# A change to a kernel

A Trainium2 kernel in raw Bass. Each change is traced through the code before it is run; then its result is given, and at the end why.

## The inputs

From the reference program:

~~~python
D_MODEL = 1024
BATCH = 1
SEQ = 256
DEPTH = 2
DEC_BATCH = 8
DEC_SEQ = 1
PAST_LEN = 256
PAGE_SIZE = 128
D_MIX = D_MODEL
HEAD_DIM = 64
GROUP_W = D_MIX // 4
C_A = GROUP_W
CONV_A_W = 31
H_B = GROUP_W // HEAD_DIM
DV_B = HEAD_DIM
DK_B = HEAD_DIM // 2
GLA_RANK = 16
GLA_TAU = 16.0
GLA_CHUNK = 64
C_C = GROUP_W
CONV_C_W = 3
H_D = GROUP_W // HEAD_DIM
DH_D = HEAD_DIM
Q_BLOCK = 128
FORGET_BIAS_INIT = 3.0
D_FF = ((8 * D_MODEL // 3 + 127) // 128) * 128
EPS = 1e-6
NEG_INF = -1e30
OFF_A = 0
N_A = 2 * C_A
OFF_B = OFF_A + N_A
N_B = 2 * H_B * DK_B + 2 * H_B * DV_B + GLA_RANK
OFF_C = OFF_B + N_B
N_C = 3 * C_C
OFF_D = OFF_C + N_C
N_D = 3 * H_D * DH_D + H_D
N_IN = OFF_D + N_D
kernel_name = 'hymba_style_conformer_gla_shortconv_fox_decoder_step'
F32 = jnp.float32
~~~

The reference program's inputs, by name, type and shape:

~~~text
x_prompt: float32 [1, 256, 1024]
x_sample: float32 [8, 1, 1024]
state_conv_a: float32 [2, 8, 30, 256]
state_gla: float32 [2, 8, 4, 32, 64]
state_conv_c: float32 [2, 8, 2, 256]
cache_k: float32 [2, 20, 128, 4, 64]
cache_v: float32 [2, 20, 128, 4, 64]
cache_logf: float32 [2, 20, 128, 4]
page_table: int32 [8, 2]
ffn1_pre_g: float32 [2, 1024]
ffn1_post_g: float32 [2, 1024]
ffn1_w_gate: float32 [2, 1024, 2816]
ffn1_w_up: float32 [2, 1024, 2816]
ffn1_w_down: float32 [2, 2816, 1024]
mix_pre_g: float32 [2, 1024]
mix_post_g: float32 [2, 1024]
w_in: float32 [2, 1024, 2836]
w_out: float32 [2, 1024, 1024]
a_conv_w: float32 [2, 31, 256]
a_conv_b: float32 [2, 256]
a_ln_g: float32 [2, 256]
a_ln_b: float32 [2, 256]
b_gate_w2: float32 [2, 16, 128]
b_gate_b: float32 [2, 128]
b_out_norm_g: float32 [2, 256]
c_conv_w: float32 [2, 3, 256]
d_forget_b: float32 [2, 4]
ffn2_pre_g: float32 [2, 1024]
ffn2_post_g: float32 [2, 1024]
ffn2_w_gate: float32 [2, 1024, 2816]
ffn2_w_up: float32 [2, 1024, 2816]
ffn2_w_down: float32 [2, 2816, 1024]
~~~

## The kernel

This version passes the check below. Parts that the changes do not touch are left out, as marked.

~~~python
from contextlib import ExitStack
import concourse.bass as bass
from concourse import mybir
F32 = mybir.dt.float32
F32R = mybir.dt.float32r
I32 = mybir.dt.int32
ALU = mybir.AluOpType
ACT = mybir.ActivationFunctionType
AX = mybir.AxisListType
P = 128
L = 2
D = 1024
TP, TD = 256, 8
NT = TP + TD
KD = D // P
FF = 2816
KF = FF // P
NPOOL, PAGE, NPAGES = 20, 128, 2
EPS = 1e-6
LN_HALF = -0.6931471805599453
TAPS_A, TAPS_C = 31, 3
H = 4
# ... lines 23 to 29 stand in the diff
ORDER = list(PHASES)
# ... lines 31 to 34 left out
PAR = {}
# ... lines 36 to 38 left out
    PAR[_n] = _at
    _at += _w
NPAR = _at
# ... lines 42 to 59 stand in the diff
    with ExitStack() as ctx:
        def sb(name, shape, dt=F32, scope=ctx):
            return scope.enter_context(nc.sbuf_tensor(name, shape, dt))
# ... lines 63 to 66 left out
        ymix = yg
# ... lines 68 to 71 left out
        par = sb("par", [P, NPAR])
        gain0 = sb("gain0", [P, KD])
        con = sb("con", [P, NCON])
        biases = sb("biases", [P, 3])
        rs_y = sb("rs_y", [P, NT])
        rs_h = sb("rs_h", [P, NT])
        ln_t = sb("ln_t", [P, NT])
        y_acc = sb("y_acc", [P, NT])
        h_acc = sb("h_acc", [P, NT])
# ... lines 81 to 90 left out
        proj = sb("proj", [P, 24, NT])
# ... lines 92 to 96 left out
        o_rs = lvf[:, 2 * NT:4 * NT].rearrange("p (a b) -> p a b", a=2)
# ... lines 98 to 101 left out
            scores = sb("scores", [P, 512], F32, scope)
# ... lines 103 to 108 stand in the diff
        kdt = sb("kdt", [P, 2, P])
        state = sb("state", [P, H, H * DV])
        v_diag = state[:, :, :].rearrange("p a (b v) -> p (a b) v", v=DV)
        st_tmp = sb("st_tmp", [P, TD, DV])
        sg = sb("sg", [P, 2, NT])
        a_pad = sb("a_pad", [P, 2, TAPS_A - 1 + TP])
# ... lines 115 to 122 left out
        a_dec = sb("a_dec", [P, 2, TD, TAPS_A])
# ... lines 124 to 129 left out
        d_all = sb("d_all", [P, 2, TP])
# ... lines 131 to 141 stand in the diff
        ub += [quad[:, h * 512:(h + 1) * 512] for h in range(2)]
        mb = [quad[:, h * 512:(h + 1) * 512] for h in range(2, 4)]
        mb += [ctx.enter_context(nc.psum_tensor(f"mb{i}", [P, 512], F32)) for i in range(6, 8)]
        NORM = mb[3][:, 0:NT]
        fox_bank = (mb[0], mb[1], ub[2], ub[3])
        S = {n: ctx.enter_context(nc.semaphore(n)) for n in per}
# ... lines 148 to 152 left out
        def sig(name, times=1, n=1):
            tally[name] = tally.get(name, 0) + n * times
            return S[name], n
        def at(l, name, k):
            assert not isinstance(k, int) or k + INIT.get(name, 0) > 0, (name, k)
            return S[name], l * per[name] + k + INIT.get(name, 0)
        def const(name, cols, part=P):
            return con[0:part, CON[name]:CON[name] + cols]
        ident, ones, blk = const("ident", P), const("ones", P), const("blk", P)
# ... lines 162 to 205 left out
        def multiply_unit(eng, out, slot, x_hi, x_lo, tiles, k0, first, last, reps, ready=None):
# ... lines 207 to 325 left out
        def _(pe):
# ... lines 327 to 366 left out
            def after(l, **counts):
                pe.wait_ge(setup, 16 * 3)
                for name, k in counts.items():
                    pe.wait_ge(*at(l, name, k))
            def rows(i):
# ... lines 372 to 378 stand in the diff
                    k_in, q_in = lv[:, 4 + i % 2, :], q_lv[:, i % 2, :]
                if i >= 1:
                    after(l, b_msk=i)
                for c in range(4):
                    for h in range(H):
                        r, col = slice(DK * h, DK * (h + 1)), h * 512 + c // 2 * CH
                        mm = pe.matmul(quad[rows(c % 2), col:col + CH], k_in[r, c * CH:(c + 1) * CH], q_in[r, c * CH:(c + 1) * CH],
                                       start=True, stop=True)
                mm.then_inc(*sig("b_sc"))
            def transposes(bank, src, name):
                for g in range(2):
                    for j in range(2):
                        mm = pe.transpose(bank[:, (2 * g + j) * P:(2 * g + j + 1) * P], src[:, j, g * P:(g + 1) * P], ident)
                mm.then_inc(*sig(name))
# ... lines 393 to 404 stand in the diff
                after(l, b_vt=1, b_kdt=1, b_msk=7)
                for c in range(4):
                    mm = pe.matmul(ub[2 + c % 2][:, (c // 2) * TP:(c // 2 + 1) * TP], kdt[rows(c % 2), c // 2, :], vtok[rows(c % 2), c // 2, :],
                                   start=True, stop=True)
                mm.then_inc(*sig("b_kv"))
            def gla_outputs(l):
                after(l, b_S=3, b_kvd=1, b_msk=7, b_qe=1)
                for c in (1, 0, 3, 2):
                    for j in range(2):
# ... lines 414 to 416 left out
                        for i in range(2):
                            h = 2 * j + i
# ... lines 419 to 456 stand in the diff
                for h in range(H):
                    out = mb[2][rows(h % 2), h // 2 * TP:(h // 2 + 1) * TP]
                    pe.matmul(out, vtok[:, 0, h * DV:(h + 1) * DV], smT[:, h, 0:TP], start=True, stop=False)
                    mm = pe.matmul(out[:, P:TP], vtok[:, 1, h * DV:(h + 1) * DV], smT[:, h, TP:3 * P], start=False, stop=True)
                mm.then_inc(*sig("d_o"))
            def decode_scores(l, u):
                after(l, d_qd=4, keys_in=256, b_kdt=1)
                for j in range(2):
                    for v in range(4):
                        at_q = (j * TD + 4 * u + v) * 32
                        mm = pe.matmul(mb[3][32 * v:32 * v + 32, 0:TP], qd[:, at_q:at_q + 32],
                                       pages[:, (4 * u + v) * NPAGES:(4 * u + v + 1) * NPAGES, j * P:(j + 1) * P],
                                       start=u == 0 and j == 0, stop=u == 1 and j == 1)
                mm.then_inc(*sig("d_dsc"))
# ... lines 471 to 490 left out
            def decode_gather(l):
                after(l, d_dall=1)
                for j in range(2):
                    for u in range(2):
# ... lines 495 to 516 stand in the diff
                if n == 19:
                    fox_scores(l, 2)
                    fox_scores(l, 3)
# ... lines 520 to 537 stand in the diff
                multiply_first(pe, l, "in", hg_hi, hg_lo, ub, IN_WIDTH, "hg_ready", 0)
                pe.wait_ge(*at(l, "h_acc", 9))
                pe.matmul(NORM, ones, h_acc[:, :], start=True, stop=True).then_inc(*sig("h_sum"))
                for n in range(GROUP, 24):
                    pe.wait_ge(S["split_done"], l * UNITS + PHASES["in"][0] + n + 1 + RING)
                    if n >= 4:
                        pe.wait_ge(*at(l, "proj", {4: 1, 5: 2}.get(n, n - 1)))
# ... lines 545 to 551 stand in the diff
                    if n >= 4:
# ... lines 553 to 560 left out
        def _(act):
# ... lines 562 to 617 left out
            def after(l, **counts):
                for name, k in counts.items():
                    act.wait_ge(*at(l, name, k))
# ... lines 621 to 628 left out
            def level_decays(l, i):
                after(l, b_D=2 * i if i < 7 else 13)
                if i >= 3:
# ... lines 632 to 638 stand in the diff
                    after(l, proj=2)
                    softplus(l, lft[:, :], proj[0:H, FG, :], par[0:H, PAR["bf"]:PAR["bf"] + 1], "d_sp")
# ... lines 641 to 659 stand in the diff
                    act.activation(kdt[:, :, :].rearrange("p a b -> p (a b)"), mb[3][:, 0:TP], ACT.Copy).then_inc(*sig("b_kdt"))
                if n == 14:
# ... lines 662 to 664 left out
                    for j in range(2):
                        for i in range(2):
# ... lines 667 to 673 stand in the diff
                        act.activation(o[:, :, :, c, :].rearrange("p j g t -> p g j t"), mb[c][:, 0:TP].rearrange("p (g j t) -> p g j t", g=2, j=2),
# ... lines 675 to 681 stand in the diff
                    after(l, d_vT=1)
                    act.activation(vtok[:, :, :].rearrange("p a b -> p (a b)"), mb[2][:, :], ACT.Copy).then_inc(*sig("d_vt"))
                if n == 19:
                    after(l, d_dmx=1)
                    act.activation(sd[:, :], sd[:, :], ACT.Exp, bias=dstat[:, 1:2], accum_out=dstat[:, 2:3]).then_inc(*sig("d_dex"))
# ... lines 687 to 728 stand in the diff
# ... lines 729 to 732 left out
                def outp(i, n, reps, lead):
                    round_unit(act, lead, reps)
                    if n == 0:
# ... lines 736 to 742 stand in the diff
# ... lines 743 to 758 left out
        def _(dve):
# ... lines 760 to 797 left out
            def after(l, **counts):
                for name, k in counts.items():
                    dve.wait_ge(*at(l, name, k))
# ... lines 801 to 804 left out
            def level_exponents(l, i):
                if i >= 3:
                    after(l, b_E=i - 2)
                out = lv[:, i % 2, :]
                if i == 7:
                    b, out = (t.rearrange("p (n m) -> p n m", m=CH) for t in (bc[:, 0:TP], out))
                    dve.tensor_tensor(out, b[:, :, CH - 1:CH].to_broadcast([P, TP // CH, CH]), b, ALU.subtract).then_inc(*sig("b_D"))
                    return
                m = LEVELS[i]
                b, out = (t.rearrange("p (n two m) -> p n two m", two=2, m=m) for t in (bc[:, 0:TP], out))
                mid = b[:, :, 0, m - 1:m].to_broadcast([P, TP // (2 * m), m])
                dve.tensor_tensor(out[:, :, 0, :], mid, b[:, :, 0, :], ALU.subtract).then_inc(*sig("b_D"))
                dve.tensor_tensor(out[:, :, 1, :], b[:, :, 1, :], mid, ALU.subtract).then_inc(*sig("b_D"))
            def level_keys(l, i):
                after(l, b_E=i, proj=4)
                if i >= 3:
                    after(l, b_sc=i - 1, b_msk=i - 2)
                dve.tensor_tensor(lv[:, 4 + i % 2, :], proj[:, BK, 0:TP], lv[:, 2 + i % 2, :], ALU.mult).then_inc(*sig("b_kt"))
            def level_mask(l, i):
                if i == 0:
                    after(l, b_sc=1)
                found = quad[:, :].rearrange("p (h x) -> p h x", h=H)[:, :, 0:P].rearrange("p h (g t) -> p g h t", g=2)
                out = scores[:, :].rearrange("p (g h t) -> p g h t", g=2, h=H)
                mask = const("lvm", 7 * CH)[:, i * CH:(i + 1) * CH].unsqueeze(1).unsqueeze(1).to_broadcast([P, 2, H, CH])
                if i == 0:
# ... lines 830 to 847 stand in the diff
                    dve.tensor_tensor_scan(bc[:, 0:TP], const("rst", TP), la[:, 0:TP], 0.0, ALU.mult, ALU.add).then_inc(*sig("b_bc"))
# ... lines 849 to 852 left out
                if n == 8:
                    after(l, d_sp=3, proj=2)
                    log_sigmoid(l, lf[:, :], proj[0:H, FG, :], par[0:H, PAR["bf"]:PAR["bf"] + 1], lft[:, :], "d_lf")
                    after(l, d_lf=2)
# ... lines 857 to 871 stand in the diff
                                          const("hv", H * DV).unsqueeze(1).to_broadcast([P, 2, H * DV]), ALU.mult).then_inc(*sig("b_kvm"))
                    after(l, b_kvm=2)
                    for c in range(1, 4):
                        if c > 1:
                            after(l, b_S=c - 1)
                        dve.scalar_tensor_tensor(state[:, c, :], state[:, c - 1, :], eb[:, (c + 1) * CH - 1:(c + 1) * CH], state[:, c, :],
# ... lines 878 to 888 stand in the diff
# ... lines 889 to 892 left out
                if n == 16:
                    after(l, past=PAST, lfn_in=128)
                    dve.tensor_tensor_scan(tail[:, :], const("ones", TP), lfp[:, :], 0.0, ALU.mult, ALU.add).then_inc(*sig("d_ct"))
                    after(l, d_ct=1)
# ... lines 897 to 908 stand in the diff
# ... lines 909 to 918 left out
                if n == 19:
# ... lines 920 to 922 left out
# ... lines 923 to 941 stand in the diff
                    for b, part in ((0, slice(0, P)), (1, slice(P, 3 * P))):
                        dve.tensor_tensor(sm[:, :, part], sm[:, :, part],
                                          stats[:, 2, b * H:(b + 1) * H].unsqueeze(2).to_broadcast([P, H, P * (b + 1)]), ALU.mult).then_inc(*sig("d_pn"))
                if n == 22:
                    after(l, d_dpn=1, proj=18)
# ... lines 947 to 964 stand in the diff
                    dve.memset(z[:, 0:2], 0.0).then_inc(*sig("c_z1"))
                    dve.tensor_tensor(z[:, 2:], proj[:, CC + 3, 0:TP], proj[:, CX + 3, 0:TP], ALU.mult).then_inc(*sig("c_z1"))
# ... lines 967 to 979 left out
            def rest_mixed(l, first):
                for k in (first, first + 1):
                    dve.wait_ge(*at(l, "ym_hi", k + 1))
                    dve.tensor_tensor(ym_lo[:, k, :], ymix[:, k, :], ym_hi[:, k, :].bitcast(F32), ALU.subtract)\
                       .then_inc(*sig("ym_ready"))
# ... lines 985 to 987 left out
            def mixer(l):
# ... lines 989 to 991 left out
                    dve.tensor_tensor(proj[0:m, n, :], unit_bank(n)[0:m, 0:NT], rs_h[0:m, :], ALU.mult).then_inc(*sig("proj"))
                def inp(i, s, reps, lead):
# ... lines 994 to 1000 stand in the diff
                    mix(l, s)
# ... lines 1002 to 1008 stand in the diff
            dve.memset(biases[:, 0:1], EPS).then_inc(started, 1)
            dve.memset(biases[:, 1:2], LN_HALF).then_inc(started, 1)
# ... lines 1011 to 1026 left out
        def _(pool):
            def output_squares(l, q):
                pool.wait_ge(*at(l, "y_sum", q))
                pool.tensor_tensor(y_acc[:, :], con[:, 0:NT], con[:, 0:NT], ALU.subtract).then_inc(*sig("y_acc"))
# ... lines 1031 to 1033 left out
                    pool.tensor_tensor(y_acc[:, :], y_acc[:, :], y_sq[:, n % 2, :], ALU.add).then_inc(*sig("y_acc"))
            def input_squares(l, q):
                pool.wait_ge(*at(l, "h_sum", q + 1))
                pool.tensor_tensor(h_acc[:, :], con[:, 0:NT], con[:, 0:NT], ALU.subtract).then_inc(*sig("h_acc"))
# ... lines 1038 to 1040 left out
                    pool.tensor_tensor(h_acc[:, :], h_acc[:, :], h_sq[:, k % 2, :], ALU.add).then_inc(*sig("h_acc"))
# ... lines 1042 to 1062 left out
            def after(l, **counts):
                for name, k in counts.items():
                    pool.wait_ge(*at(l, name, k))
            def mix(l, n):
                if n == 0:
                    pool.wait_ge(setup, 16 * 3)
                    pool.wait_ge(S["unit_done"], l * UNITS + PHASES["in"][0] + RING)
# ... lines 1070 to 1091 stand in the diff
                        pool.tensor_tensor(v_diag[:, j * TD:(j + 1) * TD, :], proj[:, BV + j, TP:NT].unsqueeze(2).to_broadcast([P, TD, DV]),
                                           const("lvm", CH).unsqueeze(1).to_broadcast([P, TD, CH]), ALU.mult).then_inc(*sig("b_vx"))
                    pool.tensor_tensor(st[:, :, :], st[:, :, :], eb[:, TP:NT].unsqueeze(2).to_broadcast([P, TD, DV]), ALU.mult).then_inc(*sig("b_sde"))
                    after(l, b_sg=1)
                    pool.tensor_tensor(sg[:, :, :], sg[:, :, :], proj[:, BG:BG + 2, :], ALU.mult).then_inc(*sig("b_gs"))
# ... lines 1097 to 1125 stand in the diff
                after(l, proj=21, b_y=1)
# ... lines 1127 to 1149 left out
            for k in range(KD):
                pool.wait_ge(S["h_sq"], k + 1)
                pool.wait_ge(S["h_acc"], k + 1)
# ... lines 1153 to 1159 stand in the diff
                feed_forward(l, 2)
# ... lines 1161 to 1184 left out
    sb = r["sb"].reshape(L, H, DK, TD, DV).transpose(0, 3, 1, 2, 4)
# ... lines 1186 to 1193 left out
PERS = {
# ... lines 1195 to 1199 left out
    7, "d_sp": 3, "a_sg": 1, "b_sg": 1, "b_vt": 1, "b_kdt": 1, "d_qm": 2, "b_og": 3, "b_osq": 1,
# ... lines 1201 to 1211 stand in the diff
    import numpy as np
    return np.ascontiguousarray(a.reshape(L, k, P, n, P).transpose(0, 3, 2, 1, 4)).reshape(L * n, P, k * P)
def kernel(**inputs):
# ... lines 1215 to 1232 left out
    at = {ALR: off_b + 768, FG: off_d + 768, BQ: off_b, BK: off_b + 128, AV: 0, AV + 1: 128, AG: 256, AG + 1: 384,
          BG: off_b + 512, BG + 1: off_b + 640, BV: off_b + 256, BV + 1: off_b + 384}
# ... lines 1235 to 1244 left out
    par = np.zeros((P, L, NPAR), f32)
# ... lines 1246 to 1254 left out
    put("acb", tiles(g["a_conv_b"]))
# ... lines 1256 to 1265 left out
    def const(name, x):
        con[0:x.shape[0], CON[name]:CON[name] + x.shape[1]] = x
# ... lines 1268 to 1279 left out
    const("hvt", np.concatenate([2 * j + p[:, None] // DV == p[None, :] // DK for j in range(2)], 1).astype(f32))
# ... lines 1281 to 1286 stand in the diff
    x = np.concatenate([g["x_prompt"].reshape(TP, D), g["x_sample"].reshape(TD, D)])
# ... lines 1288 to 1295 left out
~~~

## The check

Each version is built for the chip and then run in the instruction-level simulator with its race detector on. The run must end, and the outputs must be finite and agree with the reference within bounds. A version can fail by a data race, a semaphore race, a deadlock, NaN or inf, wrong values, a read of memory that it has not written, or a refusal by the build. The simulator fills memory that was never written with NaN and refuses most reads of bytes that still belong to an earlier tile. The race detector takes semaphore waits and drains, with what follows from them, as order. Queue order serves between TensorE's matmuls and transposes, except in the row-tile case below; on another engine it does not order a compute instruction's write after an earlier compute instruction's read, whatever the distance. It also counts as data races, when nothing orders them, two engines on one PSUM bank and 32-partition quadrant, reads included; two matmuls from different row tiles of one tiling mode into one bank and quadrant; and two Pool instructions in which different Q7 cores both read or both write the same 16 partitions, the cores being counted from each operand's start partition. A wait on an engine's compute instruction covers its earlier compute instructions. Most reads of SBUF or PSUM bytes last written under another tensor's name are refused, padding included.

## Change 1, to the kernel above

~~~diff
--- before.py
+++ after.py
@@ -23,7 +23,7 @@
 DK, DV, CH = 32, 64, 64
 GLA_TAU = 16.0
 COLS = KD * P
-ALR, FG, BQ, BK, AV, AG, BG, BV, DQ, DKK, DVV, CB, CC, CX = 0, 1, 2, 3, 4, 6, 8, 10, 12, 14, 16, 18, 19, 20
+ALR, FG, BQ, BK, AG, BG, AV, BV, DQ, DKK, DVV, CB, CC, CX = 0, 1, 2, 3, 4, 6, 8, 10, 12, 14, 16, 18, 19, 20
 IN_WIDTH = [16, 4] + [P] * 22
 RING = 4
 PHASES = {"gu0": (0, 44), "dn0": (44, 24), "in": (68, 24), "out": (92, 8), "gu1": (100, 44), "dn1": (144, 24)}
@@ -42,18 +42,16 @@
 CON = {}
 _at = 0
 for _n, _w in (("ident", 128), ("ones", TP), ("blk", 128), ("tri", 3 * P), ("lvm", 7 * CH), ("rst", TP),
-               ("hv", H * DV), ("hvt", 2 * P), ("sel", H * P), ("heads", 2 * P), ("dec", TD), ("own", 2 * H)):
+               ("hv", H * DV), ("hvt", 2 * P), ("sel", H * P), ("heads", 2 * P), ("dec", TD), ("eye", 32), ("own", 2 * H)):
     CON[_n] = _at
     _at += _w
 NCON = _at
 LEVELS = [0, 32, 16, 8, 4, 2, 1]
-YB, YC, YD, YA = 0, 2, 4, 6
+YB, YA, YC, YD = 0, 2, 4, 6
 PATTERN = {"gu0": 4, "dn0": 12, "in": 24, "out": 8, "gu1": 4, "dn1": 12}
 PAST = 16 * (3 + TD * NPAGES)
-A_DVE = 20
 STORES = 12
 WARM = 8
-TAPS = {n: ((n - 12) * A_DVE // 8, (n - 11) * A_DVE // 8) for n in range(12, 20)}
 INIT = {"split_done": RING, "unit_done": RING, "gu_read": 4, "y_scaled": 2, "silu_ready": 2, "act_ready": 2, "act_lo": 2,
         "hg_hi": 8, "h_sq": 8, "h_acc": 9, "hg_ready": 8, "y_acc": 1, "y_sum": 1, "stored": 3}
 def decoder_kernel(nc, ins, outs, per, tally):
@@ -103,6 +101,8 @@
         sm = sb("sm", [P, H, 3 * P])
         smT = sb("smT", [P, H, 3 * P])
         smT_flat = smT[:, :, :].rearrange("p a b -> p (a b)")
+        cw = proj[:, DVV:24, :].rearrange("p a b -> p (a b)")[:, 0:2 * TAPS_A * 32].rearrange("p (c t m) -> p c t m", c=2, t=TAPS_A)
+        c_part = sb("c_part", [P, 4, 2 * TP])
         a_prod = smT_flat[:, 0:2 * TD * TAPS_A].rearrange("p (c b t) -> p c b t", c=2, b=TD)
         lft = ln_t[0:H, :]
         vtok = sb("vtok", [P, 2, TP])
@@ -131,11 +131,10 @@
         pages = sb("pages", [P, 16, TP])
         table = sb("table", [1, TD * NPAGES], I32)
         z_pad = lvf[:, 2 * NT:2 * NT + 2 * (TP + 2)].rearrange("p (a b) -> p a b", a=2)
-        a_part, a_term = (y_acc, h_acc), (rs_y, ln_t)
         la, bc = z_t[:, 0, :], z_t[:, 1, :]
         soft, eb = h_sq[:, 0, :], h_sq[:, 1, :]
         a_rs = h_sq[:, 0, :]
-        a_sqr = sg
+        a_sqr = c_part[:, 0:2, 0:NT]
         lf, cf = y_sq[0:H, 0, :], y_sq[0:H, 1, :]
         ub = [ctx.enter_context(nc.psum_tensor(f"ub{i}", [P, 512], F32)) for i in range(2)]
         quad = ctx.enter_context(nc.psum_tensor("quad", [P, H * 512], F32))
@@ -372,7 +371,7 @@
                 return slice(CH * i, CH * (i + 1))
             def gla_level(l, i):
                 if i == 0:
-                    after(l, b_qs=1)
+                    after(l, b_qs=1, proj=4)
                     k_in, q_in = proj[:, BK, :], proj[:, BQ, :]
                 else:
                     after(l, b_kt=i, b_qbl=i)
@@ -393,12 +392,12 @@
             def gla_tokens(l):
                 after(l, proj=12)
                 transposes(mb[2], proj[:, BV:BV + 2, :], "b_vT")
-                after(l, b_kt=7)
+                after(l, b_kt=7, a_in=1, a_cw=1, b_msk=7)
                 for g in range(2):
                     mm = pe.transpose(mb[3][:, g * P:(g + 1) * P], lv[:, 5, g * P:(g + 1) * P], ident)
                 mm.then_inc(*sig("b_kdT"))
             def gla_updates(l):
-                after(l, b_vx=2, b_msk=7)
+                after(l, b_vx=2, a_ev=4)
                 for j in range(2):
                     mm = pe.matmul(mb[0][:, :], const("hvt", P * 2)[:, j * P:(j + 1) * P], v_diag[:, j * TD:(j + 1) * TD, :], start=j == 0, stop=j == 1)
                 mm.then_inc(*sig("b_vb"))
@@ -419,38 +418,53 @@
                             mm = pe.matmul(out[rows(i), :], vtok[rows(c % 2), c // 2, h * DV:(h + 1) * DV],
                                            scores[rows(c % 2), (c // 2 * H + h) * CH:(c // 2 * H + h + 1) * CH], start=c == 0, stop=True)
                 mm.then_inc(*sig("b_o"))
-                after(l, b_prod=1)
+                after(l, b_prod=1, a_all=2)
                 for b in range(TD):
                     for i in range(2):
                         mm = pe.matmul(mb[2][rows(i), 2 * b:2 * b + 2], st_tmp[:, b, :], const("hv", H * DV)[:, i * DV::2 * DV], start=True, stop=True)
                 mm.then_inc(*sig("b_od"))
             def gla_norm(l):
-                after(l, b_osq=1, d_sm=2)
+                after(l, b_osq=1)
                 for j in range(2):
                     mm = pe.matmul(mb[j][:, 0:NT], blk, o_sq[:, j, :], start=True, stop=True)
                 mm.then_inc(*sig("b_gn"))
+            def conv_taps(l):
+                for c in range(2):
+                    for step in range(8):
+                        for q in range(4):
+                            for j in range(4):
+                                t, r = 4 * step + j, slice(32 * q, 32 * q + 32)
+                                if t < TAPS_A:
+                                    mm = pe.matmul(quad[32 * j:32 * j + 32, 512 * q + TP * c:512 * q + TP * (c + 1)], cw[r, c, t, :], a_pad[r, c, t:t + TP],
+                                                   start=step == 0, stop=t + 4 >= TAPS_A)
+                mm.then_inc(*sig("a_conv"))
+            def conv_join(l):
+                after(l, a_ev=4, b_vt=1)
+                for q in range(4):
+                    mm = pe.matmul(mb[2][32 * q:32 * q + 32, :], const("eye", 32), c_part[:, q, :], start=True, stop=True)
+                mm.then_inc(*sig("a_join"))
             def conv_sum(l):
-                after(l, a_all=2, a_db=1, d_sm=4)
+                after(l, a_all=2, a_db=1, b_kvm=2)
                 for c in range(2):
                     mm = pe.matmul(ub[2][:, 0:NT], ones, ymix[:, YA + c, :], start=c == 0, stop=c == 1)
                 mm.then_inc(*sig("a_sum"))
             def conv_var(l):
-                after(l, a_sq=1)
+                after(l, a_sq=1, b_kvm=2)
                 for c in range(2):
                     mm = pe.matmul(ub[3][:, 0:NT], ones, a_sqr[:, c, :], start=c == 0, stop=c == 1)
                 mm.then_inc(*sig("a_var"))
             def fox_scores(l, h):
-                after(l, d_qm=2, d_cf=2, proj=16, b_og=3)
+                after(l, d_qm=2, d_cf=2, proj=16, b_rs=2, a_cen=2)
+                if h == 3:
+                    after(l, a_rsd=1)
                 for out, q0, n in ((fox_bank[h][:, 0:P], 0, P), (fox_bank[h][:, P:3 * P], P, TP)):
                     pe.matmul(out, qm[:, h, q0:q0 + P], proj[:, DKK + h // 2, 0:n], start=True, stop=False)
                     mm = pe.matmul(out, const("sel", H * P, H)[:, h * P:(h + 1) * P], cf[:, 0:n], start=False, stop=True)
                 mm.then_inc(*sig("d_sc"))
             def fox_transposes(l, h):
-                after(l, d_pn=2, b_rs=2)
-                if h >= 2:
-                    after(l, d_pt=h - 1)
+                after(l, d_pn=2)
                 for i in range(3):
-                    mm = pe.transpose(mb[h % 2][:, i * P:(i + 1) * P], sm[:, h, i * P:(i + 1) * P], ident)
+                    mm = pe.transpose(fox_bank[h][:, i * P:(i + 1) * P], sm[:, h, i * P:(i + 1) * P], ident)
                 mm.then_inc(*sig("d_pT"))
             def fox_outputs(l):
                 after(l, d_pt=4, d_vt=1, d_dt=1)
@@ -495,22 +509,27 @@
                         mm = pe.matmul(mb[3][:, TD * j:TD * (j + 1)], d_all[:, u, j * P:(j + 1) * P], const("dec", TD), start=u == 0, stop=u == 1)
                 mm.then_inc(*sig("d_dg"))
             def mix(l, n):
-                if n == 4:
+                if n == 3:
                     after(l, proj=1)
                     pe.matmul(mb[2][:, 0:NT], par[0:16, PAR["wa2"]:PAR["wa2"] + P], proj[0:16, ALR, :], start=True, stop=True).then_inc(*sig("b_z"))
-                if 6 <= n <= 12:
-                    gla_level(l, n - 6)
+                if 5 <= n <= 11:
+                    gla_level(l, n - 5)
+                if n == 12:
+                    gla_tokens(l)
+                    conv_taps(l)
                 if n == 13:
-                    gla_tokens(l)
-                if n == 14:
+                    conv_join(l)
                     gla_updates(l)
                     decode_scores(l, 0)
+                if n == 14:
+                    decode_scores(l, 1)
                 if n == 15:
-                    decode_scores(l, 1)
-                if n == 16:
+                    conv_sum(l)
                     gla_outputs(l)
                 if n == 17:
                     decode_new(l)
+                    conv_var(l)
+                    gla_norm(l)
                 if n == 18:
                     fox_scores(l, 0)
                     fox_scores(l, 1)
@@ -520,18 +539,15 @@
                     after(l, proj=18, b_og=3)
                     transposes(mb[2], proj[:, DVV:DVV + 2, :], "d_vT")
                 if n == 20:
-                    gla_norm(l)
                     decode_back(l)
                 if n == 21:
                     decode_spread(l)
                     decode_outputs(l, 0)
-                    conv_sum(l)
                 if n == 22:
                     decode_outputs(l, 1)
                     for h in range(H):
                         fox_transposes(l, h)
                 if n == 23:
-                    conv_var(l)
                     fox_outputs(l)
                     decode_gather(l)
             def mixer(l):
@@ -545,7 +561,7 @@
                     multiply_unit(pe, unit_bank(n)[:, 0:NT], n % RING, hg_hi, hg_lo, KD, 0, True, True, 1)
                     mix(l, n)
                 pe.wait_ge(*at(l, "proj", 24))
-                pe.wait_ge(*at(l, "a_cen", 2))
+                pe.wait_ge(*at(l, "d_pt", 4))
                 multiply_first(pe, l, "out", ym_hi, ym_lo, ub, [P] * GROUP, "ym_ready", 0)
                 for n in range(GROUP, KD):
                     pe.wait_ge(S["split_done"], l * UNITS + PHASES["out"][0] + n + 1 + RING)
@@ -632,7 +648,7 @@
                     after(l, b_kt=i - 2, b_qbl=i - 2)
                 act.activation(lv[:, 2 + i % 2, :], lv[:, i % 2, :], ACT.Exp, scale=1 / GLA_TAU).then_inc(*sig("b_E"))
             def mix(l, n):
-                if n == 5:
+                if n == 4:
                     after(l, b_z=1)
                     softplus(l, soft[:, :], mb[2][:, 0:NT], par[:, PAR["ba"]:PAR["ba"] + 1], "b_sp")
                 if n == 8:
@@ -641,19 +657,22 @@
                 if n == 4:
                     after(l, proj=3)
                     act.activation(proj[:, BQ, :], proj[:, BQ, :], ACT.Copy, scale=DK ** -0.5).then_inc(*sig("b_qs"))
-                if n == 6:
+                if n == 5:
                     after(l, b_bc=2)
                     act.activation(eb[:, :], bc[:, :], ACT.Exp, scale=1 / GLA_TAU).then_inc(*sig("b_eb"))
                     level_decays(l, 1)
-                if 7 <= n <= 12:
-                    level_decays(l, n - 5)
-                if n == 10:
+                if 6 <= n <= 11:
+                    level_decays(l, n - 4)
+                if n == 8:
                     act.preload_act_table(ACT.Sigmoid)
-                    after(l, proj=10)
+                    after(l, proj=8)
                     act.activation(proj[:, AG:AG + 2, :], proj[:, AG:AG + 2, :], ACT.Sigmoid).then_inc(*sig("a_sg"))
                     act.activation(sg[:, :, :], proj[:, BG:BG + 2, :], ACT.Sigmoid).then_inc(*sig("b_sg"))
                     act.preload_act_table_set("natural_log_exp_and_others")
-                if n == 14:
+                if n == 13:
+                    after(l, a_conv=1)
+                    for q in range(4):
+                        act.activation(c_part[:, q, :], quad[:, 512 * q:512 * (q + 1)], ACT.Copy).then_inc(*sig("a_ev"))
                     after(l, b_vT=1)
                     act.activation(vtok[:, :, :].rearrange("p a b -> p (a b)"), mb[2][:, :], ACT.Copy).then_inc(*sig("b_vt"))
                     after(l, b_kdT=1)
@@ -667,7 +686,12 @@
                             spots = qd[:, 258 * j + i:258 * j + i + 264].rearrange("p (u x) -> p u x", u=2)[:, :, 0:128:32]
                             act.activation(spots[rows(i)], proj[rows(i), DQ + j, TP:NT].rearrange("p (u v) -> p u v", u=2), ACT.Copy)\
                                .then_inc(*sig("d_qd"))
-                if n == 17:
+                if n == 14:
+                    after(l, a_join=1)
+                    for c in range(2):
+                        act.activation(ymix[:, YA + c, 0:TP], mb[2][:, c * TP:(c + 1) * TP], ACT.Identity,
+                                       bias=par[:, PAR["acb"] + c:PAR["acb"] + c + 1]).then_inc(*sig("a_all"))
+                if n == 16:
                     after(l, b_o=1)
                     o = ymix[:, YB:YB + 2, 0:TP].rearrange("p j (g c t) -> p j g c t", g=2, c=2)
                     for c in range(2):
@@ -675,7 +699,21 @@
                                        ACT.Copy).then_inc(*sig("b_og"))
                     after(l, b_od=1)
                     act.activation(ymix[:, YB:YB + 2, TP:NT], mb[2][:, 0:16].rearrange("p (b j) -> p j b", j=2), ACT.Copy).then_inc(*sig("b_og"))
+                if n == 17:
+                    after(l, a_cen=2)
+                    act.activation(a_sqr, ymix[:, YA:YA + 2, :], ACT.Square).then_inc(*sig("a_sq"))
                 if n == 18:
+                    after(l, b_gn=1)
+                    for j in range(2):
+                        act.activation(o_rs[:, j, :], mb[j][:, 0:NT], ACT.Ln, bias=biases[:, 0:1], scale=1.0 / DV).then_inc(*sig("b_rs"))
+                    after(l, a_var=1)
+                    act.activation(a_rs[:, :], ub[3][:, 0:NT], ACT.Ln, bias=biases[:, 0:1], scale=1.0 / 256).then_inc(*sig("a_rsd"))
+                    for j in range(2):
+                        after(l, b_rs=j + 1)
+                        act.activation(o_rs[:, j, :], o_rs[:, j, :], ACT.Exp, scale=-0.5).then_inc(*sig("b_rs"))
+                    after(l, a_rsd=1)
+                    act.activation(a_rs[:, :], a_rs[:, :], ACT.Exp, scale=-0.5).then_inc(*sig("a_rsd"))
+                if n == 17:
                     after(l, b_og=3)
                     act.activation(o_sq[:, :, :], ymix[:, YB:YB + 2, :], ACT.Square).then_inc(*sig("b_osq"))
                 if n == 20:
@@ -687,42 +725,32 @@
                 if n == 21:
                     after(l, d_dpT=1)
                     act.activation(ptd[:, :, :].rearrange("p g r -> p (g r)"), mb[3][:, 0:TP], ACT.Copy).then_inc(*sig("d_ptd"))
-                    after(l, b_gn=1)
-                    for j in range(2):
-                        act.activation(o_rs[:, j, :], mb[j][:, 0:NT], ACT.Ln, bias=biases[:, 0:1], scale=1.0 / DV).then_inc(*sig("b_rs"))
-                    for j in range(2):
-                        after(l, b_rs=j + 1)
-                        act.activation(o_rs[:, j, :], o_rs[:, j, :], ACT.Exp, scale=-0.5).then_inc(*sig("b_rs"))
                     after(l, d_mx=2)
                     for h in range(H):
                         for b, part in ((0, slice(0, P)), (1, slice(P, 3 * P))):
                             act.activation(sm[:, h, part], sm[:, h, part], ACT.Exp, bias=stats[:, 0, b * H + h:b * H + h + 1],
                                            accum_out=stats[:, 1, b * H + h:b * H + h + 1]).then_inc(*sig("d_ex"))
-                if n == 22:
-                    round_mixed(l, YB)
-                    after(l, a_cen=2, b_t=2)
-                    act.activation(a_sqr[:, :, :], ymix[:, YA:YA + 2, :], ACT.Square).then_inc(*sig("a_sq"))
-                    for h in range(H):
-                        probabilities(l, h)
-                if n == 23:
-                    after(l, a_var=1)
-                    act.activation(a_rs[:, :], ub[3][:, 0:NT], ACT.Ln, bias=biases[:, 0:1], scale=1.0 / 256).then_inc(*sig("a_rsd"))
-                    after(l, a_rsd=1)
-                    act.activation(a_rs[:, :], a_rs[:, :], ACT.Exp, scale=-0.5).then_inc(*sig("a_rsd"))
+                if n == 21:
                     act.preload_act_table(ACT.Silu)
-                    after(l, d_o=1)
-                    act.activation(ymix[:, YD:YD + 2, 0:TP], mb[2][:, :].rearrange("p (a b) -> p a b", a=2), ACT.Copy).then_inc(*sig("d_y"))
                     after(l, a_nrm=1)
                     for c in range(2):
                         act.activation(ymix[:, YA + c, :], ymix[:, YA + c, :], ACT.Silu, scale=par[:, PAR["alg"] + c:PAR["alg"] + c + 1],
                                        bias=par[:, PAR["alb"] + c:PAR["alb"] + c + 1]).then_inc(*sig("a_y"))
+                if n == 22:
+                    round_mixed(l, YB)
+                    for h in range(H):
+                        probabilities(l, h)
+                if n == 23:
+                    round_mixed(l, YA)
+                    after(l, d_o=1)
+                    act.activation(ymix[:, YD:YD + 2, 0:TP], mb[2][:, :].rearrange("p (a b) -> p a b", a=2), ACT.Copy).then_inc(*sig("d_y"))
             def round_mixed(l, first):
                 after(l, **{YB: dict(b_y=1), YA: dict(a_y=2), YD: dict(d_y=1, d_dy=1), YC: dict(c_y=1, c_y1=1)}[first])
                 for k in (first, first + 1):
                     act.activation(ym_hi[:, k, :], ymix[:, k, :], ACT.Copy).then_inc(*sig("ym_hi"))
             def probabilities(l, h):
                 after(l, d_pT=h + 1)
-                act.activation(smT[:, h, :], mb[h % 2][:, 0:3 * P], ACT.Copy).then_inc(*sig("d_pt"))
+                act.activation(smT[:, h, :], fox_bank[h][:, 0:3 * P], ACT.Copy).then_inc(*sig("d_pt"))
             def mixer(l):
                 def inp(i, s, reps, lead):
                     round_unit(act, lead, reps)
@@ -736,7 +764,7 @@
                         act.preload_act_table_set("natural_log_exp_and_others")
                     act.wait_ge(S["unit_done"], l * UNITS + PHASES["out"][0] + n + 1 + RING)
                     output_tile(l, 1, n, ub[n % 4], n % 2, reps)
-                for first in range(2, KD, 2):
+                for first in (YC, YD):
                     round_mixed(l, first)
                 steps(act, "out", l, outp, 8)
                 boundary(l, 1)
@@ -830,18 +858,8 @@
                     dve.tensor_tensor(out, found, mask, ALU.mult).then_inc(*sig("b_msk"))
                 else:
                     dve.copy_predicated(out, mask.bitcast(I32), found).then_inc(*sig("b_msk"))
-            def conv_taps(l, first, last):
-                for t in range(first, last):
-                    for c in range(2):
-                        k = 2 * t + c
-                        y, x, w = ymix[:, YA + c, 0:TP], a_pad[:, c, t:t + TP], par[:, PAR["acw"] + c * TAPS_A + t:PAR["acw"] + c * TAPS_A + t + 1]
-                        if t == 0:
-                            dve.tensor_scalar(y, x, w, par[:, PAR["acb"] + c:PAR["acb"] + c + 1], ALU.mult, ALU.add).then_inc(*sig("a_tap"))
-                        else:
-                            after(l, a_tap=k - 1)
-                            dve.scalar_tensor_tensor(y, x, w, y, ALU.mult, ALU.add).then_inc(*sig("a_tap"))
             def mix(l, n):
-                if n == 5:
+                if n == 4:
                     after(l, b_z=1, b_sp=3)
                     log_sigmoid(l, la[:, :], mb[2][:, 0:NT], par[:, PAR["ba"]:PAR["ba"] + 1], soft[:, :], "b_la")
                     after(l, b_la=2)
@@ -857,15 +875,19 @@
                     dve.tensor_tensor_scan(cf[:, 0:TP], const("ones", TP, H), lf[:, 0:TP], 0.0, ALU.mult, ALU.add).then_inc(*sig("d_cf"))
                     after(l, d_cf=1)
                     dve.tensor_scalar(cf[:, 0:TP], cf[:, 0:TP], -8.0, None, ALU.mult).then_inc(*sig("d_cf"))
+                if 5 <= n <= 11:
+                    if n <= 9:
+                        level_exponents(l, n - 2)
+                    level_keys(l, n - 4)
                 if 6 <= n <= 12:
-                    if n <= 10:
-                        level_exponents(l, n - 3)
-                    level_keys(l, n - 5)
-                if 7 <= n <= 13:
-                    level_mask(l, n - 7)
-                if n == 12:
-                    after(l, a_in=2)
-                if n == 15:
+                    level_mask(l, n - 6)
+                if n == 13:
+                    after(l, a_dp=2)
+                    dve.tensor_reduce(ymix[:, YA:YA + 2, TP:NT], a_prod[:, :, :, :], AX.X, ALU.add).then_inc(*sig("a_dr"))
+                    after(l, a_dr=1)
+                    dve.tensor_tensor(ymix[:, YA:YA + 2, TP:NT], ymix[:, YA:YA + 2, TP:NT],
+                                      par[:, PAR["acb"]:PAR["acb"] + 2].unsqueeze(2).to_broadcast([P, 2, TD]), ALU.add).then_inc(*sig("a_db"))
+                if n == 14:
                     after(l, b_kv=1, b_vb=1)
                     for c in range(2):
                         dve.tensor_tensor(state[:, c::2, :], ub[2 + c][:, :].rearrange("p (g v) -> p g v", g=2),
@@ -878,11 +900,11 @@
                                                  ALU.mult, ALU.add).then_inc(*sig("b_S"))
                     dve.tensor_tensor(st_tmp[:, :, :], mb[0][:, :].rearrange("p (b v) -> p b v", v=DV),
                                       proj[:, BK, TP:NT].unsqueeze(2).to_broadcast([P, TD, DV]), ALU.mult).then_inc(*sig("b_kvd"))
-                if n == 16:
+                if n == 15:
                     after(l, b_sd=1)
                     dve.tensor_tensor(st_tmp[:, :, :], st[:, :, :], proj[:, BQ, TP:NT].unsqueeze(2).to_broadcast([P, TD, DV]), ALU.mult)\
                        .then_inc(*sig("b_prod"))
-                if n == 17:
+                if n == 16:
                     after(l, proj=16)
                     dve.wait_ge(zeroed, 1)
                     spots = pm[:, :].rearrange("p (v x u j i) -> p x i j u v", v=4, x=4, u=2, j=2)
@@ -897,12 +919,11 @@
                     dve.tensor_tensor(dstat[:, 0:1], tail[:, TP - 1:TP], lfn[:, :], ALU.add).then_inc(*sig("d_ct"))
                     after(l, d_ct=2)
                     dve.tensor_scalar(tail[:, :], tail[:, :], -1.0, dstat[:, 0:1], ALU.mult, ALU.add).then_inc(*sig("d_ct"))
-                if n == 18:
-                    after(l, a_dp=2)
-                    dve.tensor_reduce(ymix[:, YA:YA + 2, TP:NT], a_prod[:, :, :, :], AX.X, ALU.add).then_inc(*sig("a_dr"))
-                    after(l, a_dr=1)
-                    dve.tensor_tensor(ymix[:, YA:YA + 2, TP:NT], ymix[:, YA:YA + 2, TP:NT],
-                                      par[:, PAR["acb"]:PAR["acb"] + 2].unsqueeze(2).to_broadcast([P, 2, TD]), ALU.add).then_inc(*sig("a_db"))
+                if n == 16:
+                    after(l, a_sum=1, a_all=2, a_db=1)
+                    for c in range(2):
+                        dve.scalar_tensor_tensor(ymix[:, YA + c, :], ub[2][:, 0:NT], -1.0 / 256, ymix[:, YA + c, :], ALU.mult, ALU.add)\
+                           .then_inc(*sig("a_cen"))
                 if n in (19, 20):
                     for h in (2 * (n - 19), 2 * (n - 19) + 1):
                         biased(l, h)
@@ -923,19 +944,18 @@
                     dve.tensor_scalar(sd[:, :], sd[:, :], dstat[:, 3:4], None, ALU.mult).then_inc(*sig("d_dp"))
                     after(l, d_dp=1)
                     dve.tensor_scalar(p_new[:, :], const("dec", TD), sd[:, TP:TP + 1], None, ALU.mult).then_inc(*sig("d_dp"))
-                if n in TAPS:
-                    conv_taps(l, *TAPS[n])
-                if n == 20:
-                    after(l, a_tap=2 * A_DVE, a_ptap=2 * (TAPS_A - A_DVE))
-                    for c in range(2):
-                        dve.tensor_tensor(ymix[:, YA + c, 0:TP], ymix[:, YA + c, 0:TP], a_part[c][:, 0:TP], ALU.add).then_inc(*sig("a_all"))
-                if n == 21:
+                if n == 19:
+                    after(l, a_rsd=2)
+                    dve.tensor_tensor(ymix[:, YA:YA + 2, :], ymix[:, YA:YA + 2, :], a_rs[:, :].unsqueeze(1).to_broadcast([P, 2, NT]), ALU.mult)\
+                       .then_inc(*sig("a_nrm"))
+                if n == 19:
                     after(l, b_rs=4, b_gs=1)
                     for j in range(2):
                         dve.scalar_tensor_tensor(o_rs[:, j, :], sg[:, j, :], par[:, PAR["bng"] + j:PAR["bng"] + j + 1], o_rs[:, j, :],
                                                  ALU.mult, ALU.mult).then_inc(*sig("b_t"))
                     after(l, b_t=2)
                     dve.tensor_tensor(ymix[:, YB:YB + 2, :], ymix[:, YB:YB + 2, :], o_rs[:, :, :], ALU.mult).then_inc(*sig("b_y"))
+                if n == 21:
                     after(l, d_ex=8)
                     dve.reciprocal(stats[:, 2, :], stats[:, 1, :]).then_inc(*sig("d_ri"))
                     after(l, d_ri=1)
@@ -947,18 +967,12 @@
                     dve.tensor_tensor(d_tmp[:, :].rearrange("p (j b) -> p j b", j=2), mb[2][:, 0:2 * TD].rearrange("p (j b) -> p j b", j=2),
                                       proj[:, DVV:DVV + 2, TP:NT], ALU.mult).then_inc(*sig("d_dt"))
                     rest_mixed(l, YB)
-                    after(l, a_sum=1)
-                    for c in range(2):
-                        dve.scalar_tensor_tensor(ymix[:, YA + c, :], ub[2][:, 0:NT], -1.0 / 256, ymix[:, YA + c, :], ALU.mult, ALU.add)\
-                           .then_inc(*sig("a_cen"))
                 if n == 23:
+                    rest_mixed(l, YA)
                     after(l, d_dpv=2)
                     dve.tensor_tensor(d_all[:, :, :].rearrange("p u (h v) -> p (u h) v", v=DV), mb[3][:, :].rearrange("p (a v) -> p a v", v=DV),
                                       const("own", 2 * H).unsqueeze(2).to_broadcast([P, 2 * H, DV]), ALU.mult).then_inc(*sig("d_dall"))
                 if n == 24:
-                    after(l, a_rsd=2)
-                    dve.tensor_tensor(ymix[:, YA:YA + 2, :], ymix[:, YA:YA + 2, :], a_rs[:, :].unsqueeze(1).to_broadcast([P, 2, NT]), ALU.mult)\
-                       .then_inc(*sig("a_nrm"))
                     z, y = z_pad[:, 1, :], ymix[:, YC + 1, :]
                     w = [par[:, PAR["ccw"] + TAPS_C + t:PAR["ccw"] + TAPS_C + t + 1] for t in range(TAPS_C)]
                     after(l, proj=24, b_y=1)
@@ -994,7 +1008,7 @@
                     rest_unit(dve, lead, reps)
                     if s == 1:
                         dve.wait_ge(*at(l, "rh_ready", 4))
-                    if s == 13:
+                    if s == 12:
                         after(l, b_sc=7, b_msk=6)
                     if s >= 1:
                         evacuate(s - 1)
@@ -1002,7 +1016,7 @@
                 steps(dve, "in", l, inp, 24)
                 evacuate(23)
                 mix(l, 24)
-                for first in range(2, KD, 2):
+                for first in (YC, YD):
                     rest_mixed(l, first)
                 steps(dve, "out", l, lambda i, s, reps, lead: rest_unit(dve, lead, reps), 8)
                 boundary(l, 1)
@@ -1070,22 +1084,30 @@
                     after(l, stored=0)
                     zero = con[:, 0:2 * (TAPS_A - 1)].rearrange("p (a b) -> p a b", a=2)
                     pool.tensor_tensor(a_pad[:, :, 0:TAPS_A - 1], zero, zero, ALU.subtract).then_inc(*sig("a_z"))
+                    pool.tensor_tensor(cw[:, :, :, :].rearrange("p c t m -> p (c t) m"), const("eye", 32).unsqueeze(1).to_broadcast([P, 2 * TAPS_A, 32]),
+                                       par[:, PAR["acw"]:PAR["acw"] + 2 * TAPS_A].unsqueeze(2).to_broadcast([P, 2 * TAPS_A, 32]), ALU.mult).then_inc(*sig("a_cw"))
                     zero = con[:, 0:H * NT].rearrange("p (a b) -> p a b", a=H)
                     pool.tensor_tensor(qm[:, :, :], zero, zero, ALU.subtract).then_inc(*sig("d_qz"))
                 if n == 4:
                     after(l, b_qs=1, b_eb=1)
                     pool.tensor_tensor(qe[:, :], proj[:, BQ, 0:TP], eb[:, 0:TP], ALU.mult).then_inc(*sig("b_qe"))
-                if 6 <= n <= 11:
-                    i = n - 5
+                if 5 <= n <= 10:
+                    i = n - 4
                     after(l, b_E=i)
                     if i >= 3:
                         after(l, b_sc=i - 1)
                     pool.tensor_tensor(q_lv[:, i % 2, :], proj[:, BQ, 0:TP], lv[:, 2 + i % 2, :], ALU.mult).then_inc(*sig("b_qbl"))
                 if n == 10:
-                    after(l, a_sg=1, past=PAST)
+                    after(l, a_sg=1, past=PAST, proj=10)
                     pool.tensor_tensor(a_pad[:, :, TAPS_A - 1:], proj[:, AV:AV + 2, 0:TP], proj[:, AG:AG + 2, 0:TP], ALU.mult).then_inc(*sig("a_in"))
                     pool.tensor_tensor(a_dec[:, :, :, TAPS_A - 1], proj[:, AV:AV + 2, TP:NT], proj[:, AG:AG + 2, TP:NT], ALU.mult)\
                         .then_inc(*sig("a_in"))
+                if n == 11:
+                    after(l, a_in=2)
+                    for c in range(2):
+                        pool.tensor_tensor(a_prod[:, c, :, :], a_dec[:, c, :, :],
+                                           par[:, PAR["acw"] + c * TAPS_A:PAR["acw"] + (c + 1) * TAPS_A].unsqueeze(1).to_broadcast([P, TD, TAPS_A]),
+                                           ALU.mult).then_inc(*sig("a_dp"))
                 if n == 12:
                     after(l, proj=12, b_eb=1)
                     for j in range(2):
@@ -1097,29 +1119,6 @@
                 if n == 14:
                     after(l, b_kvd=1, b_sde=1)
                     pool.tensor_tensor(st[:, :, :], st[:, :, :], st_tmp[:, :, :], ALU.add).then_inc(*sig("b_sd"))
-                    after(l, a_in=2)
-                    for c in range(2):
-                        pool.tensor_tensor(a_prod[:, c, :, :], a_dec[:, c, :, :],
-                                           par[:, PAR["acw"] + c * TAPS_A:PAR["acw"] + (c + 1) * TAPS_A].unsqueeze(1).to_broadcast([P, TD, TAPS_A]),
-                                           ALU.mult).then_inc(*sig("a_dp"))
-                if n in (13, 15, 17):
-                    first = A_DVE + (n - 13) // 2 * (TAPS_A - A_DVE) // 3
-                    for t in range(first, A_DVE + ((n - 13) // 2 + 1) * (TAPS_A - A_DVE) // 3):
-                        done = 2 * (t - A_DVE)
-                        for c in range(2):
-                            x = a_pad[:, c, t:t + TP]
-                            w = par[:, PAR["acw"] + c * TAPS_A + t:PAR["acw"] + c * TAPS_A + t + 1].to_broadcast([P, TP])
-                            if t == A_DVE:
-                                if c == 0:
-                                    after(l, a_in=2, h_sum=2)
-                                pool.tensor_tensor(a_part[c][:, 0:TP], x, w, ALU.mult).then_inc(*sig("a_ptap"))
-                                continue
-                            after(l, a_ptap=done - 1 + c)
-                            pool.tensor_tensor(a_term[c][:, 0:TP], x, w, ALU.mult).then_inc(*sig("a_pmul"))
-                        if t > A_DVE:
-                            for c in range(2):
-                                after(l, a_pmul=done - 1 + c)
-                                pool.tensor_tensor(a_part[c][:, 0:TP], a_part[c][:, 0:TP], a_term[c][:, 0:TP], ALU.add).then_inc(*sig("a_ptap"))
                 if n == 24:
                     short_conv(l)
             def short_conv(l):
@@ -1153,7 +1152,7 @@
                 pool.tensor_tensor(h_acc[:, :], h_acc[:, :], h_sq[:, k % 2, :], ALU.add).then_inc(S["h_acc"], 1)
             with pool.Fori(0, L) as l:
                 feed_forward(l, 0)
-                for n in (0, 4, 6, 7, 8, 9, 10, 11, 12, 13, 14, 15, 17, 24):
+                for n in (0, 4, 5, 6, 7, 8, 9, 10, 11, 12, 14, 24):
                     mix(l, n)
                 output_squares(l, 1)
                 input_squares(l, 1)
@@ -1201,11 +1200,11 @@
     "d_dex": 1, "d_vt": 1, "d_ptd": 1, "b_rs": 4, "d_ex": 8, "ym_hi": 8, "a_sq": 1, "d_pt": 4, "a_rsd": 2,
     "d_y": 1, "a_y": 2, "split_done": 168, "par_ready": 1, "gu_read": 88, "z_ready": 24, "h_ready": 24,
     "hg_ready": 24, "proj": 24, "b_la": 2, "b_bc": 2, "b_D": 13, "b_kt": 7, "b_msk": 7, "d_lf": 2, "d_cf": 2,
-    "a_tap": 40, "b_kvm": 2, "b_S": 3, "b_kvd": 1, "b_prod": 1, "d_ct": 3, "a_dr": 1, "a_db": 1,
+    "a_cw": 1, "a_conv": 1, "a_ev": 4, "a_join": 1, "b_kvm": 2, "b_S": 3, "b_kvd": 1, "b_prod": 1, "d_ct": 3, "a_dr": 1, "a_db": 1,
     "d_ds": 2, "d_dmx": 1, "d_sm": 4, "d_dri": 1, "d_dp": 2, "d_mx": 2, "a_all": 2, "b_t": 2, "b_y": 1, "d_ri":
     1, "d_pn": 2, "ym_ready": 8, "a_cen": 2, "a_nrm": 1, "c_z1": 3, "c_t1": 6, "c_y1": 1, "d_dt": 1, "d_dy": 1,
     "act_ready": 44, "act_lo": 44, "y_acc": 24, "h_acc": 27, "a_z": 1, "d_qz": 1, "b_qe": 1,
-    "b_qbl": 6, "a_in": 2, "b_vx": 2, "b_sde": 1, "b_gs": 1, "a_ptap": 22, "a_pmul": 20, "b_sd": 1, "a_dp": 2,
+    "b_qbl": 6, "a_in": 2, "b_vx": 2, "b_sde": 1, "b_gs": 1, "b_sd": 1, "a_dp": 2,
     "d_pm": 2, "c_z": 3, "c_t": 8, "c_y": 1
 }
 def packed(a, k, n):
@@ -1281,6 +1280,7 @@
     r = p[:, None]
     used, head, u, seq = r % 32 < 2 * H, r % H, r // H % 2, r // H % 2 * 4 + r // 32
     const("heads", (used & (head == np.arange(2 * P)[None, :] // DV)).astype(f32))
+    const("eye", (p[:, None] % 32 == np.arange(32)[None, :]).astype(f32))
     const("dec", (used & (seq == np.arange(TD)[None, :])).astype(f32))
     const("own", (used & (u * H + head == np.arange(2 * H)[None, :])).astype(f32))
     a["con"] = con
~~~

### Trace

1. Hunks in order.
- Constants: AG=4, BG=6, AV=8, BV=10. A 32-column constant `eye` is added. YA=2, YC=4, YD=6. TAPS and A_DVE go.
- Buffers: `cw` is a view of `proj[:, 16:24]`, `c_part` is [P,4,512] new SBUF, and `a_sqr` moves from `sg` to `c_part`.
- PE: `b_z` moves to n=3 and GLA levels to 5..11. `conv_taps` into `quad` comes at 12, `conv_join` into `mb[2]` at 13, and sum, outputs, var and norm at 15/17. Fox transposes use `fox_bank[h]`.
- ACT: evacuations at 13, join read at 14, statistics at 16..18, Silu at 21, YA rounding at 23.
- DVE: taps removed, decay work one step earlier, centring at 16, `a_nrm` and `b_y` at 19.
- Pool: builds `cw` at n=0, `a_prod` at 11; partial taps removed.
- PERS, the host constant and the Pool step list follow.

2. Shape of `cw`. Eight rows of 264 give 2112 columns; 2*31*32 = 1984 fit. The Pool operands are all [P,62,32] from partition 0, so each core stays in its own partitions. `par["acw"]+c*31+t` matches the (c t) order. The tensor name remains `proj`. The wait on `setup` precedes the `con` read. The reload of `par` per layer is in omitted lines.

3. Does an evacuation overwrite `cw` before PE reads it? `evacuate(16)` is DVE step 17. DVE step 14 waits `b_kv=1`, incremented in `gla_updates` at PE 13, after `conv_taps`. A wait on an engine's compute instruction covers its earlier compute instructions. Ordered.

4. Run `conv_taps`. c=0, step 0, q=0, j=0: t=0, rows 0..31, output partitions 0..31, bank 0, start. Middle: step 3, q=2, j=1: t=13, rows 64..95, partitions 32..63, bank 2. Last: step 7, q=3, j=2: t=30; j=3 gives t=31, skipped. Columns t..t+255 of `a_pad` end at 285 of 286. Each bank sees one row tile only, so no two row tiles share a bank. The c=1 start clears bits of the whole bank in that quadrant, and the Trainium skill's PSUM page says only bits are cleared. The c=0 group is complete by then and its data stay.

5. Inputs and bank of the taps. `gla_tokens` ahead of it waits `a_in=1, a_cw=1, b_msk=7`. `a_in=1` also covers the earlier Pool padding write `a_z`. `b_msk=7` frees all quad banks from DVE reads.

6. Join. `c_part[:, q, :]` holds partition 32j+m as partial j of channel 32q+m. `eye` is one where p%32==m, so 32 output rows at 32q sum the four partials. `mb[2]` held `b_vT`; `after(l, a_ev=4, b_vt=1)` orders that read. ACT 14 adds `acb` and writes `a_all`. The 512 fp32 columns fill one bank exactly.

7. Early levels. Does `gla_level(0)` at n=5 clobber banks still holding units 2 and 3? PE at n=5 has waited only proj 2, but `after(l, b_qs=1, proj=4)` closes it. Level i at PE 5+i needs `b_kt=i` (DVE 4+i) and `b_msk=i` (DVE 5+i). DVE 11 runs key 7 after `b_sc=6` and mask 5. Level 6 at PE 11 then has `b_msk=6`. DVE 12 waits `b_sc=7` for mask 6. No cycle appears.

8. `b_z` at n=3 needs the PE loop to include 3; GROUP is omitted. The printed `if n >= 4:` inside `range(GROUP, 24)` would be idle with GROUP=4, which points to a smaller value. `soft` aliases `h_sq[:,0]`; PE waits `h_acc` 9 before NORM, ahead of `b_z`, so Pool's reads are over.

9. Projection counts. ACT 8 reads rows 4..7 after `proj=8`. Pool 10 reads AV 8,9 after `proj=10`, which is evac(9) at DVE 10. Pool 12 reads BV after `proj=12`. All match the new order.

10. Cycle at PE 13? `decode_scores(l, 0)` waits `d_qd=4`, issued in ACT step 14. That block reads DQ rows 12,13; evac(13) is DVE 14 and unit 13 is multiplied before `mix(13)`. ACT 14 first performs `round_unit(act, lead, reps)`. A distance of four units would require unit 14 and close a cycle; a smaller distance needs only units up to 13. The definition of `lead` is omitted, so this remains an uncertainty and not a finding.

11. Bank 2 of quad (`mb[0]`): `b_vb` waits `a_ev=4`, DVE reads it as `b_kvd`, and gla_outputs waits `b_kvd=1`. `gla_norm` waits `b_osq`, which follows ACT's reads of `mb[0], mb[1]`. `fox_scores` then waits `b_rs=2`. `ub[2]`: kv, `b_kvm=2`, conv_sum, `a_cen=2`, head 2. `ub[3]`: kv, `b_kvm=2`, conv_var, `a_rsd=1`, head 3. The transposes wait `d_pn=2`, after the DVE score reads. The output matmuls wait `d_pt=4`, after ACT's copies.

12. `mb[2]` chain: `b_vT`, join, then `b_od` after `a_all=2`, then `d_vT` after `b_og=3`. Each reuse has its reader waited on.

13. `a_sqr` over `c_part`: ACT 17 waits `a_cen=2`, which follows `a_sum`, `a_all`, `a_join`, so PE has read `c_part`. `a_rs` is written after `a_var`; DVE 19 waits `a_rsd=2`. The `b_y` write of YB waits `b_rs=4`, after the square read it. `o_rs` overlaps old `lv` slots whose PE reads precede `b_gn`. Some other aliases of `lvf` are omitted.

14. Same-step waits: PE 15 `b_prod` from DVE 15, needing Pool 14; PE 17 `a_sq`, `b_osq` from ACT 17, needing DVE 16. None reaches back to PE 17's output.

15. Mixed tiles. ACT rounds YB(22), YA(23), then YC, YD: tiles 0..7 in order. DVE follows the same order, so `ym_hi` k+1 names the right tile. `a_y=2` comes at ACT 21 after `a_nrm`. The Silu preload stands after the last Exp of step 21; steps 22 and 23 only copy.

16. Counts: `a_ev` 4, `a_conv` 1, `a_join` 1, `a_cw` 1, `a_all` 2, `a_cen` 2, `a_rsd` 2, `b_rs` 4 match PERS. Removed `a_tap`, `a_ptap`, `a_pmul` have no printed waits left. `c_part` adds 8192 bytes and `eye` 128; the total cannot be formed. Host ordering of the output weights is omitted.

17. Weighing. No printed line shows a fault. The riskiest new access is the quad reuse by `conv_taps` over `proj`-resident weights, closed by `after(l, b_kt=7, a_in=1, a_cw=1, b_msk=7)` and the later `b_kv` wait. The leftover risk is a deadlock at PE 13, then space. A pass is forecast.

Verdict before the run: it passes the check (chance of passing: 70 in 100).

### Result

The version passed the check. It also gave the right result on a Trainium2 chip.

## Why change 1 passed

A near version failed with a data race:

~~~text
RaceCondition: Single-core race (core 0)
READ(proj) without proper synchronization with prior op WRITE(proj) which is DVE instruction #160, but this READ is only synchronized with DVE instructions through #158.
Prior Instruction I-8305 : DVE TensorTensor wait:S[unit_done]>=R[DVE_tmp_8300] out=[dt.float32@proj_set+792:[[6336, 128], [1, 264]]] in=[dt.float32@quad_set+512:[[2048, 128], [1, 264]], dt.float32@rs_h_set:[[264, 128], [1, 264]]] op=AluOpType.mult  update:S[proj]++1
[cut]
~~~

From that version to this one:

~~~diff
--- before.py
+++ after.py
@@ -372,5 +372,5 @@
             def gla_level(l, i):
                 if i == 0:
-                    after(l, b_qs=1)
+                    after(l, b_qs=1, proj=4)
                     k_in, q_in = proj[:, BK, :], proj[:, BQ, :]
                 else:
~~~

The weak place was `gla_level(l, 0)`, moved from PE step 6 to step 5. It reads `proj[:, BK, :]`, and BK is row 3, written by the fourth `proj` increment. At n=5 the PE loop waits only `proj` 2 (`{4: 1, 5: 2}.get(n, n - 1)`). `b_qs=1` follows ACT's `after(l, proj=3)`, so it carries rows 0 to 2 only. In the old kernel the level stood at n=6, where the same expression gives `proj` 5 and covered row 3.

The line that keeps this version right is `after(l, b_qs=1, proj=4)`. The near version lacks only `proj=4`. Its message names the prior write as a DVE TensorTensor at `proj_set+792`. Since 792 = 3 * 264, that is row BK. The source is `quad_set+512`, the second bank of `quad`, times `rs_h`. The read was ordered only through DVE #158, while the write is #160. The shown part does not print the reader; it is likely the first level's matmul. The same wait also orders level 0's writes into `quad` banks 0 and 1 after the DVE reads of units 2 and 3.

The rule is the checker's: only waits and drains, with what follows from them, order DVE against PE. The skill's overview likewise says that engines are ordered only by semaphores.

The trace in hindsight. The forecast was right. Step 7 decided it: it saw that PE at n=5 "has waited only proj 2" and closed the place with `after(l, b_qs=1, proj=4)`. It asked only about the banks of units 2 and 3, and never named the read of row BK that the near run reports.



Step 8 rested on the omitted GROUP and step 10 on the omitted `lead`. Step 13 left other aliases of `lvf` open, and step 16 the space total and the host order of the output weights. The pass settles these for the simulator: the build fits, no cycle forms and the values agree. The chip run separately gave the right result.

To carry over. When a matmul block is moved to an earlier loop step, list every operand row and output bank it uses and recount whether the loop's step-dependent wait, plus what the block's own waits imply, still covers the last write or read of each.
